# A change to a kernel

A Trainium2 kernel in raw Bass. Each change is traced through the code before it is run; then its result is given, and at the end why.

## The inputs

From the reference program:

~~~python
D_MODEL = 1024
BATCH = 1
SEQ = 512
DEPTH = 1
HEAD_DIM = 64
FOX_HEADS = 8
FOX_W = FOX_HEADS * HEAD_DIM
CONV_WIDTH = 512
CONV_K = 3
NSA_HEADS = 8
NSA_KV_GROUPS = 2
NSA_W = NSA_HEADS * HEAD_DIM
NSA_KV_W = NSA_KV_GROUPS * HEAD_DIM
CMP_LEN = 32
CMP_STRIDE = 16
SEL_LEN = 64
SEL_TOP = 16
WIN = 512
Q_BLOCK = 128
D_FF = 2816
FFN_CONV_K = 3
N_BRANCH = 3
EPS = 1e-6
NEG_INF = -1e30
FORCE_BONUS = 1e4
IN_SIZES = (D_MODEL, D_MODEL, D_MODEL,
            FOX_W, FOX_W, FOX_W, FOX_HEADS,
            CONV_WIDTH, CONV_WIDTH, CONV_WIDTH,
            NSA_W,
            NSA_KV_W, NSA_KV_W,
            NSA_KV_W, NSA_KV_W,
            NSA_KV_W, NSA_KV_W,
            NSA_HEADS * 3)
IN_DIM = sum(IN_SIZES)
FOX_F_OFFSET = 3 * D_MODEL + 3 * FOX_W
kernel_name = 'hybrid_fox_shortconv_nsa_block'
~~~

The reference program's inputs, by name, type and shape:

~~~text
x: float32 [1, 512, 1024]
norm_mix_g: float32 [1, 1024]
w_in: float32 [1, 1024, 7456]
b_in: float32 [1, 7456]
cmp_pe_k: float32 [1, 32, 64]
cmp_w1_k: float32 [1, 2048, 64]
cmp_w2_k: float32 [1, 64, 64]
cmp_pe_v: float32 [1, 32, 64]
cmp_w1_v: float32 [1, 2048, 64]
cmp_w2_v: float32 [1, 64, 64]
sc_conv_w: float32 [1, 3, 512]
w_br_a: float32 [1, 512, 1024]
w_br_b: float32 [1, 512, 1024]
w_br_c: float32 [1, 512, 1024]
w_o: float32 [1, 1024, 1024]
norm_ffn_g: float32 [1, 1024]
w_up: float32 [1, 1024, 5632]
ffn_conv_w: float32 [1, 3, 2816]
w_down: float32 [1, 2816, 1024]
norm_final_g: float32 [1024]
~~~

## The kernel

This version passes the check below. Parts that the changes do not touch are left out, as marked.

~~~python
import concourse.bass as bass
from concourse import mybir
from contextlib import ExitStack
D_MODEL = 1024
SEQ = 512
HEAD_DIM = 64
FOX_HEADS = 8
NSA_HEADS = 8
BR_W = 512
D_FF = 2816
CMP_LEN = 32
CMP_STRIDE = 16
EPS = 1e-6
NEG = -8e30
SCALE = HEAD_DIM ** -0.5
P128 = 128
KT = D_MODEL // P128
QT = SEQ // P128
FT = D_FF // P128
PAIRS = FOX_HEADS // 2
CH = KT * P128
O_GA, O_GB, O_GC = 0, D_MODEL, 2 * D_MODEL
O_FQ = 3 * D_MODEL
O_FK = O_FQ + BR_W
O_FV = O_FK + BR_W
O_FF = O_FV + BR_W
O_CB = O_FF + FOX_HEADS
O_CC = O_CB + BR_W
O_CX = O_CC + BR_W
O_NQ = O_CX + BR_W
O_KC = O_NQ + BR_W
O_VC, O_KS, O_VS, O_KW, O_VW = (O_KC + P128 * n for n in range(1, 6))
O_NG = O_VW + P128
C_GATE = 0
C_FQ, C_FK = 24, 28
C_CB, C_CC, C_CX = 32, 36, 40
C_NQ = 44
C_NK = 48
C_SC = 52
C_GMIX, C_GFFN = 64, 72
C_PEK = 80
N_COLS1 = C_PEK + CMP_LEN
C_FFN = 0
C_PEV = 3 * FT
# ... lines 45 to 49 left out
N_FOX, T_FOX = 7, 7
N_CMP, T_CMP = N_FOX + 6 * PAIRS, T_FOX + 6 * PAIRS
N_NSA, T_NSA = N_CMP + 2, T_CMP + 2
N_MIX, T_MIX = N_NSA + 8 * PAIRS, T_NSA + 10 * PAIRS
N_WO, T_WO = N_MIX + 6, T_MIX + 10
N_UP, T_UP = N_WO + 8, T_WO + 8
N_DN, T_DN = N_UP + 2 * FT, T_UP + 2 * FT
N_END = N_DN + FT - 1
NSA_TILES = (0, 1, 2, 3, 5, 6, 7, 9)
Z_FOX = (1, 1)
Z_CMP = tuple(z + 3 * PAIRS for z in Z_FOX)
Z_NSA = tuple(z + 1 for z in Z_CMP)
Z_MIX = tuple(z + 5 * PAIRS for z in Z_NSA)
Z_WO = tuple(z + 5 for z in Z_MIX)
Z_UP = tuple(z + 4 for z in Z_WO)
MIX_ORDER = (("gc", 6), ("yc", 0), ("yc", 2), ("gc", 7), ("yc", 4), ("yc", 6))
BLK = 32
N_BLK = SEQ // CMP_STRIDE
CZ_W = 2 * N_BLK + 2
P_LEN = [P128 * (i + 1) for i in range(QT)]
P_OFF = [0, 128, 384, 768]
P_ALL = sum(P_LEN)
T_LEN = [SEQ - P128 * j for j in range(QT)]
T_OFF = [0, 512, 1024, 896]
def hybrid_block(nc, x, norm_mix_g, w_in, b_in, cmp_pe_k, cmp_w1_k, cmp_w2_k, cmp_pe_v, cmp_w1_v,
                 cmp_w2_v, sc_conv_w, w_br_a, w_br_b, w_br_c, w_o, norm_ffn_g, w_up, ffn_conv_w,
                 w_down, norm_final_g, out):
    F = mybir.dt.float32
    R = mybir.dt.float32r
    ACT = mybir.ActivationFunctionType
    ALU = mybir.AluOpType
    AX = mybir.AxisListType
# ... lines 82 to 85 left out
    with ExitStack() as ctx:
        def sb(name, shape, dt=F, scope=ctx):
            return scope.enter_context(nc.sbuf_tensor(name, shape, dt))
        def sem(name):
            return ctx.enter_context(nc.semaphore(name))
# ... lines 91 to 100 left out
        ident = sb("ident", [P128, P128])
# ... lines 102 to 109 left out
        with ExitStack() as s:
            x_in = sb("x_in", [P128, QT, D_MODEL], F, s)
            x_n = sb("x_n", [P128, QT, D_MODEL], F, s)
        with ExitStack() as s:
            v_f = sb("v_f", [P128, QT, BR_W], F, s)
            v2_f = sb("v2_f", [P128, QT, 2, P128], F, s)
        with ExitStack() as s:
            x2_t = sb("x2_t", [P128, QT, D_MODEL], F, s)
        br_hi = sb("br_hi", [P128, 2 * PAIRS, SEQ], R)
        with ExitStack() as s:
            x2_b = sb("x2_b", [P128, QT * D_MODEL], F, s)
        br_lo = sb("br_lo", [P128, 2 * PAIRS, SEQ], R)
        att = ExitStack()
        q_hi = sb("q_hi", [P128, SEQ], R, att)
        q_lo = sb("q_lo", [P128, SEQ], R, att)
        nk_hi = sb("nk_hi", [P128, 4, SEQ], R, att)
        nk_lo = sb("nk_lo", [P128, 4, SEQ], R, att)
        vn = sb("vn", [P128, 2, 2, QT, P128], R, att)
        with ExitStack() as s:
            rows1 = sb("rows1", [N_COLS1, P128], F, s)
# ... lines 130 to 183 left out
            g_a = sb("g_a", [P128, SEQ], F, s)
            g_b = sb("g_b", [P128, SEQ], F, s)
            alibi = sb("alibi", [P128, 2, SEQ], F, s)
            o_s = sb("o_s", [P128, SEQ], F, s)
            o_t = sb("o_t", [P128, SEQ], F, s)
        att.close()
        ffn = ExitStack()
        x2 = sb("x2", [P128, KT, SEQ], F, ffn)
        with ExitStack() as s:
            x_r = sb("x_r", [P128, QT, D_MODEL], F, s)
        act_hi = sb("act_hi", [P128, FT, SEQ], R, ffn)
        act_lo = sb("act_lo", [P128, FT, SEQ], R, ffn)
        x_sq = sb("x_sq", [P128, SEQ], F, ffn)
        x_acc = sb("x_acc", [P128, SEQ], F, ffn)
        rstd = sb("rstd", [P128, SEQ], F, ffn)
        u_t = sb("u_t", [P128, SEQ + 2], F, ffn)
        u_c = sb("u_c", [P128, SEQ], F, ffn)
        v_t = sb("v_t", [P128, SEQ], F, ffn)
        g_out = sb("g_out", [P128, D_MODEL], F, ffn)
        ffn.close()
        S = [ctx.enter_context(nc.psum_tensor(f"s_bank{n}", [P128, SEQ], F)) for n in range(5)]
        O = ctx.enter_context(nc.psum_tensor("o_bank", [P128, SEQ], F))
        Z = [ctx.enter_context(nc.psum_tensor(f"z_bank{n}", [P128, SEQ], F)) for n in range(2)]
        banks = [*S, O, *Z]
        x2_dram = nc.dram_tensor("x2_scratch", [SEQ, D_MODEL], F, kind="Internal").ap()
        cum_dram = nc.dram_tensor("cum_scratch", [FOX_HEADS, SEQ], F, kind="Internal").ap()
# ... lines 210 to 252 left out
        o_saved = sem("o_saved"); o_sum = sem("o_sum"); o_mid = sem("o_mid")
        cz_ready = sem("cz_ready"); hid_done = sem("hid_done"); hid_ready = sem("hid_ready"); sel_ready = sem("sel_ready"); hid_sum = sem("hid_sum")
        gelu_done = sem("gelu_done")
        cmp_done = sem("cmp_done"); cmp_hi = sem("cmp_hi"); cmp_lo = sem("cmp_lo")
        c_scored = sem("c_scored"); c_step = sem("c_step"); c_exp = sem("c_exp")
        c_ready = sem("c_ready"); c_t = sem("c_t"); c_t_hi = sem("c_t_hi"); c_t_lo = sem("c_t_lo")
        alibi_ready = sem("alibi_ready"); alibi_scaled = sem("alibi_scaled")
        mix_done = sem("mix_done"); gb_used = sem("gb_used")
        mix_hi = sem("mix_hi"); mix_lo = sem("mix_lo")
        xr_loaded = sem("xr_loaded"); xr_t = sem("xr_t"); xr_copied = sem("xr_copied");
        xg_hi = sem("xg_hi"); xg_lo = sem("xg_lo"); sq_done = sem("sq_done"); acc_done = sem("acc_done")
        ss_done = sem("ss_done"); rs_sqrt = sem("rs_sqrt"); rs_ready = sem("rs_ready")
        u_ready = sem("u_ready"); u_w2 = sem("u_w2"); u_step = sem("u_step"); u_silu = sem("u_silu")
        uv_done = sem("uv_done"); act_hi_done = sem("act_hi_done"); act_lo_done = sem("act_lo_done")
        down_done = sem("down_done"); x2_turned = sem("x2_turned"); x2_stored = sem("x2_stored"); x2_loaded = sem("x2_loaded")
        last_loaded = sem("last_loaded"); last_hi_done = sem("last_hi_done"); last_lo_done = sem("last_lo_done")
        y_added = sem("y_added"); y_sqd = sem("y_sqd"); y_ms = sem("y_ms"); y_sqrt = sem("y_sqrt"); y_rs = sem("y_rs")
        g_loaded = sem("g_loaded")
        y_gained = sem("y_gained"); y_low = sem("y_low"); y_high = sem("y_high"); y_stored = sem("y_stored")
# ... lines 272 to 274 left out
        N_CONST = 17
        x_bank = [S[4], O, Z[0], S[3], S[0], S[1], S[2], Z[1]]
        v2_bank = x_bank[0:QT]
        def pt_part(tile, b):
            if b < 4:
                return tile[:, b // 2, SEQ * (b % 2):SEQ * (b % 2) + SEQ], S[b][:, :]
            return tile[:, :, 2 * SEQ:P_ALL], S[4][:, :].rearrange("p (a q) -> p a q", a=2)
# ... lines 282 to 286 left out
        def _(sp):
            def view(slot, k):
                return raw[:, slot, :].rearrange("p (k m) -> p k m", k=k)
            def raw_free(n):
                if not isinstance(n, int) or n >= 2:
                    sp.wait_ge(lo_split, n - 1)
            def load8(n, slot, src, col):
                raw_free(n)
                for h in range(2):
                    sp.dma_start(view(slot, KT)[:, 4 * h:4 * h + 4, :],
                                 src[:, 4 * h:4 * h + 4, ds(col, P128)]).then_inc(raw_loaded[slot], 16)
            def load_nq(n, slot, t):
                raw_free(n)
                for g in range(2):
                    sp.dma_start(view(slot, KT)[:, :, 64 * g:64 * g + 64],
                                 w_k[:, :, ds(O_NQ + 256 * g + HEAD_DIM * t, HEAD_DIM)]).then_inc(raw_loaded[slot], 16)
            def load_ab(n, slot, m):
                raw_free(n)
                for b in range(2):
                    sp.dma_start(view(slot, KT)[:, 4 * b:4 * b + 4, :],
                                 w_br[b].rearrange("(k p) n -> p k n", p=P128)[:, :, ds(P128 * m, P128)]) \
                        .then_inc(raw_loaded[slot], 16)
# ... lines 309 to 313 left out
            for t in range(QT):
                sp.dma_start(x_in[:, t, :], x_v[:, t, :]).then_inc(x_loaded[t], 16)
            def load_v2(n, logits):
                k0, k1 = V2_K[n]
                to = raw[:, n % 2, 0:V2_W * (k1 - k0)].rearrange("p (k m) -> p k m", m=V2_W)
                if logits:
                    cols, done = ((V2_V, O_FF, FOX_HEADS), (V2_V + FOX_HEADS, O_NG, 3 * NSA_HEADS)), lg_loaded[n]
                else:
                    cols, done = ((0, O_VS, P128), (P128, O_VW, P128)), raw_loaded[n % 2]
                for c, o, m in cols:
                    sp.dma_start(to[:, :, c:c + m], w_k[:, k0:k1, o:o + m]).then_inc(done, 16)
# ... lines 325 to 335 left out
            def load_v(n):
                raw_free(n)
                for kk in range(2):
                    sp.dma_start(view(n % 2, 2)[:, kk, :], w_k[:, 2 * (n - N_V2) + kk, O_FV:O_FF]).then_inc(raw_loaded[n % 2], 16)
# ... lines 340 to 364 left out
                def load_w1(b):
                    for g in range(2):
                        for h in range(2):
                            sp.dma_start(w1[64 * g:64 * g + 64, b, ds(4 * i, 4), h, :],
                                         (cmp_w1_k, cmp_w1_v)[b][0].rearrange("(h r d) m -> h d r m", h=2, d=HEAD_DIM)[h, :, ds(4 * i, 4), :]) \
                                .then_inc(w1_loaded, 16)
# ... lines 371 to 398 left out
            def load_yc(n, m):
                raw_free(n)
                for g in range(2):
                    sp.dma_start(view(n % 2, 4)[64 * g:64 * g + 64, :, :],
                                 w_br[2].rearrange("(g t d) n -> g d t n", g=2, d=HEAD_DIM)[g, :, :, P128 * m:P128 * (m + 2)]) \
                        .then_inc(raw_loaded[n % 2], 16)
            n = N_MIX
            for step in MIX_ORDER:
                if step[0] == "yc":
                    load_yc(n, step[1])
                else:
                    load8(n, n % 2, w_k, O_GC + P128 * step[1])
                n += 1
                if step == ("yc", 2):
                    sp.wait_ge(pv_done, 2 * PAIRS + 1)
                    for t in range(QT):
                        sp.dma_start(x_r[:, t, :], x_v[:, t, :]).then_inc(xr_loaded, 16)
            for m in range(KT):
                load8(n, n % 2, wo_k, P128 * m)
                n += 1
            def load_up(i):
                load8(N_UP + 2 * i, 1, up_k, P128 * i)
                load8(N_UP + 2 * i + 1, 0, up_k, D_FF + P128 * i)
            for i in range(3):
                load_up(i)
            sp.wait_ge(x2_turned, KT)
            by_block = x2_dram.rearrange("t c -> (t c)").rearrange("(j n a i) -> a j n i", j=BLK, n=P128, a=4)
            for a in range(4):
                sp.dma_start(by_block[a], x2_b[BLK * a:BLK * a + BLK, :].rearrange("p (n i) -> p n i", i=BLK)).then_inc(x2_stored, 16)
            for i in range(3, 6):
                load_up(i)
# ... lines 430 to 434 left out
            def load_down(n, slot, j):
                raw_free(n)
                for h in range(2):
                    sp.dma_start(view(slot, 2)[:, h, :], w_down[ds(P128 * j, P128), BR_W * h:BR_W * h + BR_W]) \
                        .then_inc(raw_loaded[slot], 16)
            load_down(N_DN, 1, 0)
            load_down(N_DN + 1, 0, 1)
            sp.wait_ge(tile_done, T_DN)
            sp.dma_start(last_raw[:, :], w_down[P128 * (FT - 1):P128 * FT, :]).then_inc(last_loaded, 16)
            with sp.Fori(1, FT // 2 - 1) as i:
                load_down(N_DN + 2 * i, 1, 2 * i)
                load_down(N_DN + 2 * i + 1, 0, 2 * i + 1)
            load_down(N_END - 1, (N_END - 1) % 2, FT - 2)
            sp.dma_start(g_out[:, :], norm_final_g.rearrange("(a n) -> a n", a=1).to_broadcast([P128, D_MODEL])).then_inc(g_loaded, 16)
            out_v = out[0].rearrange("(t p) n -> p t n", p=P128)
            for t in range(QT):
# ... lines 451 to 456 left out
        def _(pool):
            def split_lo(slot, n, wide=CH):
                pool.wait_ge(hi_split, n + 1)
                pool.tensor_tensor(w_lo[:, slot, 0:wide], raw[:, slot, 0:wide], w_hi[:, slot, 0:wide].bitcast(F), ALU.subtract) \
                    .then_inc(lo_split, 1)
            pool.memset(rows1[:, HEAD_DIM:P128], 0.0).then_inc(rows_zero, 1)
            pool.memset(rows2[:, HEAD_DIM:P128], 0.0).then_inc(rows_zero, 1)
            pool.memset(ident[:, :], 0.0).then_inc(consts, 1)
            pool.memset(ones[:, :], 1.0).then_inc(consts, 1)
            pool.wait_ge(consts, 1)
# ... lines 467 to 490 left out
            def split_lo_v2(n):
                split_lo(n % 2, n, V2_W * (V2_K[n][1] - V2_K[n][0]))
# ... lines 493 to 522 left out
            pool.wait_ge(pv_done, PAIRS + 1)
            pool.wait_ge(conv_lo, PAIRS + 1)
            pool.wait_ge(cmp_done, 2)
            for a in range(2):
                pool.iota(alibi[:, a, :], [[1, SEQ]], base=P128 - SEQ, channel_multiplier=-1,
                          allow_small_or_imprecise_dtypes=True).then_inc(alibi_ready, 1)
            pool.wait_ge(alibi_ready, 2)
            pool.affine_select(out=alibi[:, :, :], in_=alibi[:, :, :], compare_op=ALU.is_ge, fill=64 * NEG,
                               base=SEQ - P128, pattern=[[0, 2], [-1, SEQ]], channel_multiplier=1).then_inc(alibi_ready, 1)
            with pool.Fori(0, (N_END - 1 - N_NSA - 2) // 2) as i:
                split_lo(1, N_NSA + 2 * i + 2)
                split_lo(0, N_NSA + 2 * i + 3)
            pool.wait_ge(last_hi_done, 1)
            pool.tensor_tensor(last_lo[:, :], last_raw[:, :], last_hi[:, :].bitcast(F), ALU.subtract).then_inc(last_lo_done, 1)
            split_lo(1, N_END - 1)
        @block.tensor
        def _(pe):
            def mm3(out, w, r, first, last):
                pe.matmul(out, w[0], r[0], start=first, stop=False)
                pe.matmul(out, w[0], r[1], start=False, stop=False)
                return pe.matmul(out, w[1], r[0], start=False, stop=last)
            def wt(slot, k, k_tiles=KT, m=0):
                wide = CH // k_tiles
                o = k * wide + m
                return w_hi[:, slot, o:o + P128], w_lo[:, slot, o:o + P128]
            def project(slot, z, n, z_count, act=(h_hi, h_lo), ready=None):
                pe.wait_ge(z_free[z], z_count)
                pe.wait_ge(lo_split, n + 1)
                for k in range(KT):
                    if ready:
                        pe.wait_ge(ready, k + 1)
                    mm = mm3(Z[z][:, :], wt(slot, k), (act[0][:, k, :], act[1][:, k, :]), k == 0, k == KT - 1)
                mm.then_inc(tile_done, 1)
            def branch(slot, z, n, z_count, br, k0):
                pe.wait_ge(z_free[z], z_count)
                pe.wait_ge(lo_split, n + 1)
                for k in range(PAIRS):
                    mm = mm3(Z[z][:, :], wt(slot, k0 + k), (br_hi[:, br + k, :], br_lo[:, br + k, :]), k == 0, k == PAIRS - 1)
                mm.then_inc(tile_done, 1)
            def scores(kh, kl, pair, saved=None):
                def qk(heads, i, place):
                    for part in range(3):
                        for a in heads:
                            rows, toks = slice(64 * a, 64 * a + 64), slice(P128 * i, P128 * i + P128)
                            bank, col = place[a]
                            mm = pe.matmul(S[bank][:, col:col + P_LEN[i]], (q_hi, q_hi, q_lo)[part][rows, toks],
                                           (kh, kl, kh)[part][rows, 0:P_LEN[i]], start=(part == 0), stop=(part == 2))
                            if part == 2 and i != 2:
                                mm.then_inc(a1_scored if heads == (0,) else scored, 1)
                if saved is None:
                    qk((0,), 1, {0: (0, 0)})
# ... lines 574 to 582 left out
                def pt(a, j, bank, col):
                    for i in range(j, QT):
                        mm = pe.transpose(S[bank][:, col + P128 * (i - j):col + P128 * (i - j + 1)],
                                          p_f[:, a, P_OFF[i] + P128 * j:P_OFF[i] + P128 * (j + 1)], ident[:, :])
                    return mm
# ... lines 588 to 594 left out
            def product(v, pair, first, last):
                for b, tiles in enumerate((((0, 0),), ((0, 1), (0, 3)), ((1, 0),), ((1, 1), (1, 3)), ((0, 2), (1, 2)))):
                    pe.wait_ge(pt_lo_done, 5 * pair + b + 1 + 1)
                    for a, j in tiles:
                        o = T_OFF[j]
                        to = (O, S[0])[a][:, P128 * j:SEQ]
                        pe.matmul(to, v[:, a, j, :], pt_hi[:, a, o:o + T_LEN[j]], start=first[a] and j == 0, stop=False)
                        mm = pe.matmul(to, v[:, a, j, :], pt_lo[:, a, o:o + T_LEN[j]], start=False, stop=last[a] and j == 2)
                return mm
            for done in (pv_done, c_t):
                pe.sem_inc(done, 1)
            def x_tile(k, t):
                return pe.transpose(x_bank[k][:, P128 * t:P128 * t + P128], x_n[:, t, P128 * k:P128 * k + P128], ident[:, :])
# ... lines 608 to 742 left out
                    pe.wait_ge(o_lo_done, 2 * PAIRS + 1)
                    for mt in range(2):
                        pe.wait_ge(z_free[tau % 2], Z_MIX[tau % 2] + tau // 2)
                        for k in range(PAIRS):
                            mm = mm3(Z[tau % 2][:, :], wt(n % 2, k, 4, P128 * mt), (c_hi[:, k, :], c_lo[:, k, :]),
                                     k == 0, k == PAIRS - 1)
                        mm.then_inc(tile_done, 1)
                        tau += 1
                n += 1
            pe.wait_ge(xr_loaded, 16 * QT)
            for m in range(KT):
                if m >= 4:
                    pe.wait_ge(xr_copied, m - 3)
                for t in range(QT):
                    mm = pe.transpose(S[m % 4][:, P128 * t:P128 * t + P128], x_r[:, t, P128 * m:P128 * m + P128], ident[:, :])
                mm.then_inc(xr_t, 1)
                project((N_WO + m) % 2, m % 2, N_WO + m, Z_WO[m % 2] + m // 2, (br_hi, br_lo),
                        None if m else mix_lo)
            project(1, 0, N_UP, Z_UP[0], ready=xg_lo)
            pe.wait_ge(acc_done, KT)
            pe.matmul(S[4][:, :], ones[:, :], x_acc[:, :], start=True, stop=True).then_inc(ss_done, 1)
            project(0, 1, N_UP + 1, Z_UP[1])
            with pe.Fori(1, FT) as i:
                project(1, 0, N_UP + 2 * i, Z_UP[0] + i)
                project(0, 1, N_UP + 2 * i + 1, Z_UP[1] + i)
            def down(j, t, h, whi, wlo, first, last):
                toks, cols = slice(P128 * t, P128 * t + P128), slice(BR_W * h, BR_W * h + BR_W)
                return mm3(banks[2 * t + h][:, :], (act_hi[:, j, toks], act_lo[:, j, toks]), (whi[:, cols], wlo[:, cols]), first, last)
            for j in range(FT - 2):
# ... lines 772 to 774 left out
                for t in range(QT):
                    for h in range(2):
                        if j == 0 and t == QT - 1:
                            pe.wait_ge(z_free[h], Z_UP[h] + FT)
                        mm = down(j, t, h, w_hi[:, n % 2, :], w_lo[:, n % 2, :], j == 0, False)
                mm.then_inc(tile_done, 1)
            n = N_END - 1
            pe.wait_ge(lo_split, n + 1)
            pe.wait_ge(last_lo_done, 1)
            pe.wait_ge(act_lo_done, FT + 1)
            for t in range(QT):
                for h in range(2):
                    down(FT - 2, t, h, w_hi[:, n % 2, :], w_lo[:, n % 2, :], False, False)
                    down(FT - 1, t, h, last_hi, last_lo, False, True).then_inc(down_done, 1)
        @block.scalar
        def _(act):
            def split_hi(slot, n, tiles):
                act.wait_ge(raw_loaded[slot], 32 * (n // 2) + 32)
                wide = CH
                if n < N_V2:
                    act.wait_ge(lg_loaded[n], 32)
                    wide = V2_W * (V2_K[n][1] - V2_K[n][0])
                if tiles:
                    act.wait_ge(tile_done, tiles)
                act.activation(w_hi[:, slot, 0:wide], raw[:, slot, 0:wide], ACT.Copy).then_inc(hi_split, 1)
            def split_hi_in_loop(slot, loads, tiles):
                act.wait_ge(raw_loaded[slot], 32 * loads)
                act.wait_ge(tile_done, tiles)
                act.activation(w_hi[:, slot, :], raw[:, slot, :], ACT.Copy).then_inc(hi_split, 1)
            def evac_hi(dst, src, done, bias=0.0):
                act.activation(dst, src, ACT.Identity, bias=bias).then_inc(done, 1)
            def exponentials(pair, a):
                act.wait_ge(neg_ready, pair + 1)
                for i in range(QT):
                    t = p_f[:, a, P_OFF[i]:P_OFF[i] + P_LEN[i]]
                    act.activation(t, t, ACT.Exp, bias=neg_mx[:, a, i:i + 1], accum_out=p_sum[:, a, i:i + 1]).then_inc(exp_done, 1)
            def pt_high(pair):
                for b in range(5):
                    act.wait_ge(pt_ready, 5 * pair + b + 1)
                    dst, src = pt_part(pt_hi, b)
                    act.activation(dst, src, ACT.Copy).then_inc(pt_hi_done, 1)
            act.wait_ge(eps_ready, 1)
            act.activation(act_cell[:, 0:1], eps_c[:, :], ACT.Sqrt)
            for t in range(QT):
                act.wait_ge(x_loaded[t], 16)
                act.activation(x_n[:, t, :], x_in[:, t, :], ACT.Square, accum_out=stat[:, 0, t:t + 1]).then_inc(x_ss, 1)
                act.wait_ge(x_ss, t + 1)
                act.activation(stat[:, 2, t:t + 1], stat[:, 0, t:t + 1], ACT.Sqrt, bias=eps_c[:, :], scale=1.0 / D_MODEL).then_inc(x_sqrt, 1)
# ... lines 823 to 853 left out
            def gate_c(m, z, tiles):
                act.wait_ge(tile_done, tiles)
                act.activation(g_c[:, m, :], Z[z][:, :], ACT.Tanh, bias=half_b[:, 16 + m:17 + m], scale=0.5).then_inc(z_free[z], 1)
            def fox_q(i):
                act.wait_ge(tile_done, T_FOX + 6 * i + 1)
                evac_hi(q_hi[:, :], Z[0][:, :], q_hi_done, cols1[:, ds(C_FQ + i, 1)])
                split_hi_in_loop(1, 3 * i + 5, T_FOX + 6 * i + 1)
            def fox_pair(i, last):
                T, L = T_FOX + 6 * i, 3 * i
# ... lines 863 to 907 left out
            def nsa_q(i):
                T, L = T_NSA + 10 * i, 4 * i + N_NSA // 2
                act.wait_ge(tile_done, T + 1)
                evac_hi(q_hi[:, :], Z[0][:, :], q_hi_done, cols1[:, ds(C_NQ + i, 1)])
                split_hi_in_loop(1, L + 2, T + 1)
# ... lines 913 to 919 left out
            def nsa_pair(i, first):
                T, L = T_NSA + 10 * i, 4 * i + N_NSA // 2
# ... lines 922 to 925 left out
                def tanh_gate(dst, z, col):
                    act.activation(dst, Z[z][:, :], ACT.Tanh, bias=half_b[:, col], scale=0.5).then_inc(z_free[z], 1)
# ... lines 928 to 941 left out
                act.wait_ge(c_t, i + 1 + 1)
                act.activation(c_pt_hi[:, :], O[0:64, :], ACT.Copy).then_inc(c_t_hi, 1)
                act.wait_ge(z_free[1], z1 + 2)
                act.wait_ge(tile_done, T + 6)
                tanh_gate(g_a[:, :], 1, ds(2 * i + 1, 1))
                split_hi_in_loop(1, L + 4, T + 6)
                act.wait_ge(pv_s_done, i + 1)
                act.activation(o_s[:, :], S[0][:, :], ACT.Copy).then_inc(o_saved, 1)
                exponentials(PAIRS + 2 * i + 1, 0)
                exponentials(PAIRS + 2 * i + 1, 1)
# ... lines 952 to 959 left out
                act.wait_ge(pv_done, PAIRS + i + 1 + 1)
                act.activation(c_hi[0:64, i, :], O[0:64, :], ACT.Copy).then_inc(o_hi_done, 1)
                act.wait_ge(o_sum, 2 * i + 1)
                act.activation(c_hi[64:P128, i, :], o_s[64:P128, :], ACT.Copy).then_inc(o_hi_done, 1)
            nsa_pair(0, True)
            with act.Fori(1, PAIRS) as i:
                nsa_pair(i, False)
            def mix_high(m):
                act.wait_ge(mix_done, m + 1)
                act.activation(br_hi[:, m, :], mix[:, m, :], ACT.Copy, scale=0.5).then_inc(mix_hi, 1)
            n, tau = N_MIX, 0
            pending = []
# ... lines 972 to 978 left out
                    tau += 1
                else:
                    tau += 2
                    pending = [m, m + 1]
                n += 1
            for mt in pending:
                mix_high(mt)
            for m in range(KT):
                split_hi((N_WO + m + 1) % 2, N_WO + m + 1, T_WO + m)
                act.wait_ge(xr_t, m + 1)
                act.activation(x2[:, m, :], S[m % 4][:, :], ACT.Copy).then_inc(xr_copied, 1)
                act.wait_ge(z_free[m % 2], Z_WO[m % 2] + m // 2 + 1)
                act.activation(h_hi[:, m, :], x2[:, m, :], ACT.Copy, scale=cols1[:, C_GFFN + m:C_GFFN + m + 1]).then_inc(xg_hi, 1)
            split_hi((N_UP + 1) % 2, N_UP + 1, T_UP)
            act.wait_ge(ss_done, 1)
            act.activation(rstd[:, :], S[4][:, :], ACT.Sqrt, bias=eps_c[:, :], scale=1.0 / D_MODEL).then_inc(rs_sqrt, 1)
            act.activation(act_cell[:, 3:4], eps_c[:, :], ACT.Silu)
            def up_pair(i):
                T, L = T_UP + 2 * i, i + N_UP // 2
                split_hi_in_loop(1, L + 2, T + 1)
                act.wait_ge(u_ready, i + 1)
                act.wait_ge(act_lo_done, i + 1)
                act.activation(u_c[:, :], u_t[:, 2:SEQ + 2], ACT.Copy, scale=cols2[:, ds(C_FFN + 2 * FT + i, 1)]).then_inc(u_w2, 1)
                act.wait_ge(u_step, 2 * i + 2 + 1)
                act.activation(u_c[:, :], u_c[:, :], ACT.Silu).then_inc(u_silu, 1)
                split_hi_in_loop(0, L + 3, T + 2)
                act.wait_ge(uv_done, i + 1)
                act.activation(act_hi[:, i, :], u_c[:, :], ACT.Copy).then_inc(act_hi_done, 1)
            with act.Fori(0, FT) as i:
                up_pair(i)
            T, L = T_DN, N_DN // 2
# ... lines 1010 to 1012 left out
            act.wait_ge(last_loaded, 16)
            act.activation(last_hi[:, :], last_raw[:, :], ACT.Copy).then_inc(last_hi_done, 1)
            split_hi(1, N_END - 1, T_DN + FT - 3)
            act.activation(act_cell[:, 4:5], eps_c[:, :], ACT.Sqrt)
            def square(t, h):
                act.wait_ge(y_added, 2 * t + h + 1)
                act.activation(x2[:, 2 * t + h, :], y_out[:, t, BR_W * h:BR_W * h + BR_W], ACT.Square, accum_out=stat[:, h, t:t + 1]).then_inc(y_sqd, 1)
            def root(t):
                act.wait_ge(y_ms, t + 1)
                act.wait_ge(y_sqd, 2 * t + 2)
                act.activation(stat[:, 3, t:t + 1], stat[:, 1, t:t + 1], ACT.Sqrt, bias=stat[:, 2, t:t + 1], scale=1.0 / D_MODEL).then_inc(y_sqrt, 1)
            def scale_low(t):
                act.wait_ge(y_gained, t + 1)
                act.wait_ge(y_rs, t + 1)
                act.activation(y_out[:, t, 0:BR_W], y_out[:, t, 0:BR_W], ACT.Copy, scale=stat[:, 3, t:t + 1]).then_inc(y_low, 1)
            for t in range(QT):
                square(t, 0)
# ... lines 1030 to 1035 left out
        def _(dve):
            def sub_lo(dst, src, bias, hi, done):
                dve.scalar_tensor_tensor(dst, src, bias, hi.bitcast(F), ALU.add, ALU.subtract).then_inc(done, 1)
            def pt_low(pair):
                for b in range(5):
                    dve.wait_ge(pt_hi_done, 5 * pair + b + 1)
                    if b == 0:
                        dve.wait_ge(pt_ready, 5 * pair + 5)
                    dst, src = pt_part(pt_lo, b)
                    hi, _ = pt_part(pt_hi, b)
                    dve.tensor_tensor(dst, src, hi.bitcast(F), ALU.subtract).then_inc(pt_lo_done, 1)
            score_at = {(0, 3): (4, 0, 1), (1, 3): (2, 0, 2), (0, 2): (1, 0, 3), (0, 0): (1, P_LEN[2], 3),
                        (1, 2): (3, 0, 4), (1, 0): (3, P_LEN[2], 4), (0, 1): (0, 0, 5), (1, 1): (0, P_LEN[1], 5)}
            def mask_tile(a, i, k0, k1, bias, top):
                bank, col, _ = score_at[a, i]
                return dve.tensor_tensor_reduce(p_f[:, a, P_OFF[i] + k0:P_OFF[i] + k1], S[bank][:, col + k0:col + k1],
                                                bias, SCALE, -3e38, ALU.add, ALU.max, top)
            def wait_scores(pair, a, i):
                n = score_at[a, i][2]
                if (a, i) in ((0, 3), (0, 2), (1, 3), (1, 2), (0, 1)):
                    dve.wait_ge(scored, 5 * pair + n)
                    dve.memset(wait_cell[:, n - 1:n], 0.0)
            def invert(pair, a):
                dve.wait_ge(exp_done, 8 * pair + 4 * a + 4)
                dve.reciprocal(p_inv[:, a, :], p_sum[:, a, :]).then_inc(inv_ready, 1)
            def normalise(a):
                for i in range(QT):
                    t = p_f[:, a, P_OFF[i]:P_OFF[i] + P_LEN[i]]
                    op = dve.tensor_scalar(t, t, p_inv[:, a, i:i + 1], None, ALU.mult)
                op.then_inc(normed, 1)
# ... lines 1066 to 1113 left out
            def fox_q_lo(i):
                dve.wait_ge(q_hi_done, i + 1)
                sub_lo(q_lo[:, :], Z[0][:, :], cols1[:, ds(C_FQ + i, 1)], q_hi[:, :], z_free[0])
            def fox_pair(i, last):
                T = T_FOX + 6 * i
# ... lines 1119 to 1196 left out
            with dve.Fori(0, PAIRS) as i:
                T = T_NSA + 10 * i
                z0, z1 = Z_NSA[0] + 5 * i, Z_NSA[1] + 5 * i
                def softmax_scores(pair):
                    for a, t in score_at:
                        wait_scores(pair, a, t)
                        op = mask_tile(a, t, 0, P_LEN[t], alibi[:, a, SEQ - P_LEN[t]:SEQ], mx[:, a, t:t + 1])
                    op.then_inc(masked, 1)
                    dve.wait_ge(masked, pair + 1 + 1)
                    dve.tensor_scalar(neg_mx[:, :, :], mx[:, :, :], -1.0, None, ALU.mult).then_inc(neg_ready, 1)
                def gated_norm(pair, br):
                    for a in range(2):
                        invert(pair, a)
                        dve.wait_ge(inv_ready, 4 * pair - 2 * PAIRS + 2 * a + 1)
                        g = gates[:, br, 4 * a:4 * a + 4, :][:, ds(i, 1), :].rearrange("p h t -> p (h t)")
                        dve.tensor_tensor(p_inv[:, a, :], p_inv[:, a, :], g, ALU.mult).then_inc(inv_ready, 1)
                        dve.wait_ge(inv_ready, 4 * pair - 2 * PAIRS + 2 * a + 2)
                        normalise(a)
# ... lines 1215 to 1241 left out
                def gated(m, t, z_a, z_b):
                    dve.wait_ge(z_free[1], z_a)
                    dve.wait_ge(tile_done, t + 1)
                    dve.scalar_tensor_tensor(mix[:, m, :], g_a[:, :], 1.0, Z[1][:, :], ALU.add, ALU.mult).then_inc(z_free[1], 1)
                    dve.wait_ge(z_free[0], z_b)
                    dve.wait_ge(tile_done, t + 2)
                    dve.scalar_tensor_tensor(g_b[:, :], g_b[:, :], 1.0, Z[0][:, :], ALU.add, ALU.mult).then_inc(z_free[0], 1)
                    dve.wait_ge(z_free[1], z_a + 1)
                    dve.wait_ge(z_free[0], z_b + 1)
                    dve.tensor_tensor(mix[:, m, :], mix[:, m, :], g_b[:, :], ALU.add).then_inc(gb_used, 1)
                gated(2 * i, T + 3, z1 + 1, z0 + 2)
                pt_low(PAIRS + 2 * i)
# ... lines 1254 to 1266 left out
                dve.wait_ge(o_saved, i + 1)
                dve.tensor_tensor(o_s[low, :], S[0][low, :], o_s[low, :], ALU.add).then_inc(o_sum, 1)
                dve.tensor_tensor(o_t[low, :], S[0][top, :], o_s[top, :], ALU.add).then_inc(o_sum, 1)
                dve.wait_ge(o_hi_done, 2 * PAIRS + 2 * i + 1)
                dve.tensor_tensor(c_lo[top, i, :], O[top, :], c_hi[top, i, :].bitcast(F), ALU.subtract).then_inc(o_mid, 1)
# ... lines 1272 to 1276 left out
                dve.wait_ge(o_sum, 2 * i + 2)
                dve.tensor_tensor(c_lo[low, i, :], o_t[low, :], c_lo[low, i, :].bitcast(F), ALU.add).then_inc(o_lo_done, 1)
            tau = 0
            for kind, m in MIX_ORDER:
# ... lines 1281 to 1283 left out
                for mt in (m, m + 1):
# ... lines 1285 to 1287 left out
                    g = g_c[:, mt, :]
                    dve.scalar_tensor_tensor(g, g, 1.0, Z[z][:, :], ALU.add, ALU.mult).then_inc(z_free[z], 1)
                    dve.wait_ge(z_free[z], Z_MIX[z] + tau // 2 + 1)
                    dve.tensor_tensor(mix[:, mt, :], mix[:, mt, :], g, ALU.add).then_inc(mix_done, 1)
                    tau += 1
                for mt in (m, m + 1):
                    dve.wait_ge(mix_hi, mt + 1)
                    dve.scalar_tensor_tensor(br_lo[:, mt, :], mix[:, mt, :], 0.5, br_hi[:, mt, :].bitcast(F),
                                             ALU.mult, ALU.subtract).then_inc(mix_lo, 1)
            for m in range(KT):
                z = m % 2
                dve.wait_ge(xr_copied, m + 1)
                dve.wait_ge(tile_done, T_WO + m + 1)
                dve.tensor_tensor(x2[:, m, :], Z[z][:, :], x2[:, m, :], ALU.add).then_inc(z_free[z], 1)
                dve.wait_ge(z_free[z], Z_WO[z] + m // 2 + 1)
                dve.wait_ge(xg_hi, m + 1)
                dve.scalar_tensor_tensor(h_lo[:, m, :], x2[:, m, :], cols1[:, C_GFFN + m:C_GFFN + m + 1], h_hi[:, m, :].bitcast(F),
                                         ALU.mult, ALU.subtract).then_inc(xg_lo, 1)
                if m:
                    dve.wait_ge(acc_done, m)
                sq = x_sq if m else x_acc
                dve.tensor_tensor(sq[:, :], x2[:, m, :], x2[:, m, :], ALU.mult).then_inc(sq_done if m else acc_done, 1)
                if m:
                    dve.wait_ge(sq_done, m)
                    dve.tensor_tensor(x_acc[:, :], x_acc[:, :], x_sq[:, :], ALU.add).then_inc(acc_done, 1)
            dve.memset(u_t[:, 0:2], 0.0).then_inc(rs_ready, 1)
            dve.wait_ge(rs_sqrt, 1)
            dve.reciprocal(rstd[:, :], rstd[:, :]).then_inc(rs_ready, 1)
            for m in range(KT):
                dve.transpose(x2_b[:, :].rearrange("p (b m i) -> p m b i", m=KT, i=BLK)[:, m, :, :],
                              x2[:, m, :].rearrange("p (j b) -> p b j", j=BLK)).then_inc(x2_turned, 1)
            dve.wait_ge(rs_ready, 2)
            with dve.Fori(0, FT) as i:
                T = T_UP + 2 * i
                dve.wait_ge(u_step, 2 * i + 1)
                dve.wait_ge(tile_done, T + 1)
                dve.tensor_tensor(u_t[:, 2:SEQ + 2], Z[0][:, :], rstd[:, :], ALU.mult).then_inc(z_free[0], 1)
                dve.wait_ge(z_free[0], Z_UP[0] + i + 1)
                dve.memset(u_t[:, 0:2], 0.0).then_inc(u_ready, 1)
                dve.wait_ge(u_w2, i + 1)
                for tap in (1, 0):
                    dve.scalar_tensor_tensor(u_c[:, :], u_t[:, tap:SEQ + tap], cols2[:, ds(C_FFN + FT * tap + i, 1)], u_c[:, :],
                                             ALU.mult, ALU.add).then_inc(u_step, 1)
                    dve.wait_ge(u_step, 2 * i + 2 - tap + 1)
                dve.wait_ge(tile_done, T + 2)
# ... lines 1333 to 1338 left out
            def add_residual(t, h):
                cols = slice(BR_W * h, BR_W * h + BR_W)
                dve.wait_ge(down_done, 2 * t + h + 1)
                dve.tensor_tensor(y_out[:, t, cols], banks[2 * t + h][:, :], x2_t[:, t, cols], ALU.add).then_inc(y_added, 1)
            def gain_low(t):
                dve.wait_ge(y_sqd, 2 * t + 1)
                dve.tensor_scalar(stat[:, 2, t:t + 1], stat[:, 0, t:t + 1], 1.0 / D_MODEL, EPS, ALU.mult, ALU.add).then_inc(y_ms, 1)
                dve.tensor_tensor(y_out[:, t, 0:BR_W], y_out[:, t, 0:BR_W], g_out[:, 0:BR_W], ALU.mult).then_inc(y_gained, 1)
            def scale_high(t):
                dve.wait_ge(y_sqrt, t + 1)
                dve.reciprocal(stat[:, 3, t:t + 1], stat[:, 3, t:t + 1]).then_inc(y_rs, 1)
                dve.wait_ge(y_rs, t + 1)
                dve.scalar_tensor_tensor(y_out[:, t, BR_W:D_MODEL], y_out[:, t, BR_W:D_MODEL], stat[:, 3, t:t + 1], g_out[:, BR_W:D_MODEL],
                                         ALU.mult, ALU.mult).then_inc(y_high, 1)
# ... lines 1353 to 1361 left out
_INS = ["x", "norm_mix_g", "w_in", "b_in", "cmp_pe_k", "cmp_w1_k", "cmp_w2_k", "cmp_pe_v", "cmp_w1_v",
        "cmp_w2_v", "sc_conv_w", "w_br_a", "w_br_b", "w_br_c", "w_o", "norm_ffn_g", "w_up", "ffn_conv_w",
        "w_down", "norm_final_g"]
def kernel(**inputs):
# ... lines 1366 to 1371 left out
    for name in _INS:
        a = np.ascontiguousarray(inputs[name])
        arrays[f"in_{name}"] = a
        args.append(nc.dram_tensor(f"in_{name}", a.shape, mybir.dt.from_np(a.dtype), kind="ExternalInput").ap())
    out = nc.dram_tensor("out_0", (1, SEQ, D_MODEL), mybir.dt.float32, kind="ExternalOutput").ap()
# ... lines 1377 to 1380 left out
~~~

## The check

Each version is built for the chip and then run in the instruction-level simulator with its race detector on. The run must end, and the outputs must be finite and agree with the reference within bounds. A version can fail by a data race, a semaphore race, a deadlock, NaN or inf, wrong values, a read of memory that it has not written, or a refusal by the build. The simulator fills memory that was never written with NaN and refuses most reads of bytes that still belong to an earlier tile. The race detector takes semaphore waits and drains, with what follows from them, as order. Queue order serves between TensorE's matmuls and transposes, except in the row-tile case below; on another engine it does not order a compute instruction's write after an earlier compute instruction's read, whatever the distance. It also counts as data races, when nothing orders them, two engines on one PSUM bank and 32-partition quadrant, reads included; two matmuls from different row tiles of one tiling mode into one bank and quadrant; and two Pool instructions in which different Q7 cores both read or both write the same 16 partitions, the cores being counted from each operand's start partition. A wait on an engine's compute instruction covers its earlier compute instructions. Most reads of SBUF or PSUM bytes last written under another tensor's name are refused, padding included.

## Change 1, to the kernel above

~~~diff
--- before.py
+++ after.py
@@ -190,10 +190,10 @@
         ffn = ExitStack()
         x2 = sb("x2", [P128, KT, SEQ], F, ffn)
         with ExitStack() as s:
-            x_r = sb("x_r", [P128, QT, D_MODEL], F, s)
+            x_b = sb("x_b", [P128, QT * D_MODEL], F, s)
         act_hi = sb("act_hi", [P128, FT, SEQ], R, ffn)
         act_lo = sb("act_lo", [P128, FT, SEQ], R, ffn)
-        x_sq = sb("x_sq", [P128, SEQ], F, ffn)
+        x_sq = sb("x_sq", [P128, 2, SEQ], F, ffn)
         x_acc = sb("x_acc", [P128, SEQ], F, ffn)
         rstd = sb("rstd", [P128, SEQ], F, ffn)
         u_t = sb("u_t", [P128, SEQ + 2], F, ffn)
@@ -259,7 +259,7 @@
         alibi_ready = sem("alibi_ready"); alibi_scaled = sem("alibi_scaled")
         mix_done = sem("mix_done"); gb_used = sem("gb_used")
         mix_hi = sem("mix_hi"); mix_lo = sem("mix_lo")
-        xr_loaded = sem("xr_loaded"); xr_t = sem("xr_t"); xr_copied = sem("xr_copied");
+        xb_loaded = sem("xb_loaded"); xb_turned = sem("xb_turned")
         xg_hi = sem("xg_hi"); xg_lo = sem("xg_lo"); sq_done = sem("sq_done"); acc_done = sem("acc_done")
         ss_done = sem("ss_done"); rs_sqrt = sem("rs_sqrt"); rs_ready = sem("rs_ready")
         u_ready = sem("u_ready"); u_w2 = sem("u_w2"); u_step = sem("u_step"); u_silu = sem("u_silu")
@@ -411,8 +411,10 @@
                 n += 1
                 if step == ("yc", 2):
                     sp.wait_ge(pv_done, 2 * PAIRS + 1)
-                    for t in range(QT):
-                        sp.dma_start(x_r[:, t, :], x_v[:, t, :]).then_inc(xr_loaded, 16)
+                    by_block = x[0].rearrange("t c -> (t c)").rearrange("(j n a i) -> a j n i", j=BLK, n=P128, a=4)
+                    for a in range(4):
+                        sp.dma_start(x_b[BLK * a:BLK * a + BLK, :].rearrange("p (n i) -> p n i", i=BLK), by_block[a]) \
+                            .then_inc(xb_loaded, 16)
             for m in range(KT):
                 load8(n, n % 2, wo_k, P128 * m)
                 n += 1
@@ -529,9 +531,20 @@
             pool.wait_ge(alibi_ready, 2)
             pool.affine_select(out=alibi[:, :, :], in_=alibi[:, :, :], compare_op=ALU.is_ge, fill=64 * NEG,
                                base=SEQ - P128, pattern=[[0, 2], [-1, SEQ]], channel_multiplier=1).then_inc(alibi_ready, 1)
-            with pool.Fori(0, (N_END - 1 - N_NSA - 2) // 2) as i:
+            with pool.Fori(0, (N_WO - N_NSA - 2) // 2) as i:
                 split_lo(1, N_NSA + 2 * i + 2)
                 split_lo(0, N_NSA + 2 * i + 3)
+            split_lo(N_WO % 2, N_WO)
+            split_lo((N_WO + 1) % 2, N_WO + 1)
+            for m in range(KT):
+                split_lo((N_WO + m + 2) % 2, N_WO + m + 2)
+                if m:
+                    pool.wait_ge(sq_done, m + 1)
+                    pool.wait_ge(acc_done, m - 1)
+                    pool.tensor_tensor(x_acc[:, :], x_acc[:, :], x_sq[:, m % 2, :], ALU.add).then_inc(acc_done, 1)
+            with pool.Fori(0, (N_END - 1 - N_UP - 2) // 2) as i:
+                split_lo(1, N_UP + 2 * i + 2)
+                split_lo(0, N_UP + 2 * i + 3)
             pool.wait_ge(last_hi_done, 1)
             pool.tensor_tensor(last_lo[:, :], last_raw[:, :], last_hi[:, :].bitcast(F), ALU.subtract).then_inc(last_lo_done, 1)
             split_lo(1, N_END - 1)
@@ -749,17 +762,11 @@
                         mm.then_inc(tile_done, 1)
                         tau += 1
                 n += 1
-            pe.wait_ge(xr_loaded, 16 * QT)
             for m in range(KT):
-                if m >= 4:
-                    pe.wait_ge(xr_copied, m - 3)
-                for t in range(QT):
-                    mm = pe.transpose(S[m % 4][:, P128 * t:P128 * t + P128], x_r[:, t, P128 * m:P128 * m + P128], ident[:, :])
-                mm.then_inc(xr_t, 1)
                 project((N_WO + m) % 2, m % 2, N_WO + m, Z_WO[m % 2] + m // 2, (br_hi, br_lo),
                         None if m else mix_lo)
             project(1, 0, N_UP, Z_UP[0], ready=xg_lo)
-            pe.wait_ge(acc_done, KT)
+            pe.wait_ge(acc_done, KT - 1)
             pe.matmul(S[4][:, :], ones[:, :], x_acc[:, :], start=True, stop=True).then_inc(ss_done, 1)
             project(0, 1, N_UP + 1, Z_UP[1])
             with pe.Fori(1, FT) as i:
@@ -985,10 +992,11 @@
                 mix_high(mt)
             for m in range(KT):
                 split_hi((N_WO + m + 1) % 2, N_WO + m + 1, T_WO + m)
-                act.wait_ge(xr_t, m + 1)
-                act.activation(x2[:, m, :], S[m % 4][:, :], ACT.Copy).then_inc(xr_copied, 1)
                 act.wait_ge(z_free[m % 2], Z_WO[m % 2] + m // 2 + 1)
                 act.activation(h_hi[:, m, :], x2[:, m, :], ACT.Copy, scale=cols1[:, C_GFFN + m:C_GFFN + m + 1]).then_inc(xg_hi, 1)
+                if m > 2:
+                    act.wait_ge(acc_done, m - 2)
+                act.activation(x_sq[:, m % 2, :] if m else x_acc[:, :], x2[:, m, :], ACT.Square).then_inc(sq_done, 1)
             split_hi((N_UP + 1) % 2, N_UP + 1, T_UP)
             act.wait_ge(ss_done, 1)
             act.activation(rstd[:, :], S[4][:, :], ACT.Sqrt, bias=eps_c[:, :], scale=1.0 / D_MODEL).then_inc(rs_sqrt, 1)
@@ -1296,26 +1304,22 @@
                                              ALU.mult, ALU.subtract).then_inc(mix_lo, 1)
             for m in range(KT):
                 z = m % 2
-                dve.wait_ge(xr_copied, m + 1)
+                if m == 0:
+                    dve.wait_ge(xb_loaded, 16 * 4)
+                dve.transpose(x2[:, m, :].rearrange("p (j b) -> p b j", j=BLK),
+                              x_b[:, :].rearrange("p (b m i) -> p m b i", m=KT, i=BLK)[:, m, :, :]).then_inc(xb_turned, 1)
+                dve.wait_ge(xb_turned, m + 1)
                 dve.wait_ge(tile_done, T_WO + m + 1)
                 dve.tensor_tensor(x2[:, m, :], Z[z][:, :], x2[:, m, :], ALU.add).then_inc(z_free[z], 1)
                 dve.wait_ge(z_free[z], Z_WO[z] + m // 2 + 1)
                 dve.wait_ge(xg_hi, m + 1)
                 dve.scalar_tensor_tensor(h_lo[:, m, :], x2[:, m, :], cols1[:, C_GFFN + m:C_GFFN + m + 1], h_hi[:, m, :].bitcast(F),
                                          ALU.mult, ALU.subtract).then_inc(xg_lo, 1)
-                if m:
-                    dve.wait_ge(acc_done, m)
-                sq = x_sq if m else x_acc
-                dve.tensor_tensor(sq[:, :], x2[:, m, :], x2[:, m, :], ALU.mult).then_inc(sq_done if m else acc_done, 1)
-                if m:
-                    dve.wait_ge(sq_done, m)
-                    dve.tensor_tensor(x_acc[:, :], x_acc[:, :], x_sq[:, :], ALU.add).then_inc(acc_done, 1)
+                dve.transpose(x2_b[:, :].rearrange("p (b m i) -> p m b i", m=KT, i=BLK)[:, m, :, :],
+                              x2[:, m, :].rearrange("p (j b) -> p b j", j=BLK)).then_inc(x2_turned, 1)
             dve.memset(u_t[:, 0:2], 0.0).then_inc(rs_ready, 1)
             dve.wait_ge(rs_sqrt, 1)
             dve.reciprocal(rstd[:, :], rstd[:, :]).then_inc(rs_ready, 1)
-            for m in range(KT):
-                dve.transpose(x2_b[:, :].rearrange("p (b m i) -> p m b i", m=KT, i=BLK)[:, m, :, :],
-                              x2[:, m, :].rearrange("p (j b) -> p b j", j=BLK)).then_inc(x2_turned, 1)
             dve.wait_ge(rs_ready, 2)
             with dve.Fori(0, FT) as i:
                 T = T_UP + 2 * i
~~~

### Trace

1. Hunks in order.
- Allocations: `x_r` becomes `x_b` `[128, 4096]`, also 16 KiB per partition. `x_sq` becomes `[128, 2, 512]`, 2 KiB more.
- Semaphores: `xr_loaded`, `xr_t` and `xr_copied` go; `xb_loaded` and `xb_turned` come.
- SP: four blocked loads of `x` into `x_b`.
- Pool: one `Fori` is cut into a loop, two single splits, eight splits with seven adds into `x_acc`, and a loop.
- PE: transposes into `S[0..3]` and their waits go; `acc_done` is awaited at `KT - 1`.
- ACT: the copy from `S` goes; a Square into `x_sq` or `x_acc` comes, counted by `sq_done`.
- DVE: a transpose from `x_b` into `x2` comes; the squares and sums go; the transposes into `x2_b` move from after `rs_sqrt` into the `m` loop.

2. Space. The `ffn` stack was 16 + 44 + 44 + 2 + 2 + 2 + 2 + 2 + 2 + 4 KiB plus 8 bytes, and grows by 2 KiB. The persistent buffers and the rival `att` stack are largely in lines left out, so no total can be formed. The growth is small.

3. Block load. Does `x_b` undo to token order? `by_block` indexes t*1024 + c as j, n, a, i with i of 32, a of 4, n of 128 and j of 32. One j step is 128*4*32 = 16384 elements, i.e. 16 tokens. Partition 32a + j gets, at n*32 + i, element j*16384 + n*128 + a*32 + i. Here n = 8*(token in 16) + m, so the channel is 128m + 32a + i. The view `p (b m i) -> p m b i` takes b of 16, m of 8 and i of 32. Each 32x32 block (b fixed) has rows j and columns i; transposed, row i holds j at token 16j + b, and the target `p (j b) -> p b j` is exactly that. Partition 32a + i is the channel within tile m. The mapping is the inverse of the existing store, and the values agree.

4. Are the `x_b` bytes free and later reused safely? SP waits `pv_done, 2 * PAIRS + 1` before loading, as for `x_r` at the same place. DVE waits `xb_loaded` 64, the sum of four loads, so no partial count can meet it. `act_hi` overlays `x_b`; ACT writes it after `uv_done`, which follows all DVE transposes, so that wait covers them.

5. Pool counts. N_FOX = 7, N_CMP = 31, N_NSA = 33, N_MIX = 65, N_WO = 71, N_UP = 79, N_DN = 123, N_END = 144. The first loop has (71 - 35)//2 = 18 trips: n = 35, 36 first, 53, 54 in the middle, 69, 70 last. Then 71 (slot 1) and 72 (slot 0), then 73 to 80 with slots 1, 0, ..., 0. The last loop has (143 - 81)//2 = 31 trips, 81 to 142. Then 143 follows. No split is lost and the slot parity holds.

6. Do Pool and ACT wait in a ring? Pool at m splits 73 + m, whose `hi_split` comes at the head of ACT trip m + 1. It then needs `sq_done` m + 1, from ACT trip m. ACT trip m waits `acc_done` m - 2 for m > 2. For m = 3: `acc_done` 1 comes from Pool m = 1, which needs split 74, made at the head of ACT trip 2. For m = 7: `acc_done` 5 needs Pool m = 5 and split 78, from ACT trip 6. Pool m = 7 needs split 80, made after the ACT loop at `tile_done` T_UP, which PE reaches without it. No ring.

7. Sum operands. Square m = 0 writes `x_acc`; Pool m = 1 waits `sq_done` 2, which covers it. Slot 1 is rewritten at m = 3 after `acc_done` 1, and slot 0 at m = 4 after `acc_done` 2. Pool m waits `acc_done` m - 1 before rereading `x_acc`. PE waits 7, and seven adds are made. Pool takes SBUF operands only. This closes at `pe.wait_ge(acc_done, KT - 1)`.

8. `x2` reads and writes. DVE waits `xb_turned` m + 1 before adding. ACT waits `z_free` before reading `x2[:, m, :]`. Nothing rewrites that slice meanwhile. Closed for this part.

9. The moved transposes. Which bytes is `x2_b`? After `br_hi`, a scope allocates `x2_b` `[128, 4096]` and closes; `br_lo` `[P128, 8, 512]` is allocated next. Both take 16 KiB per partition at the same stack position, so `x2_b` and `br_lo` are the same bytes.

10. Who reads `br_lo` then? PE: `project((N_WO + m) % 2, ..., (br_hi, br_lo), ...)` for m = 0 to 7, each reading all eight k slices of `br_lo`. Before the change, the `x2_b` writes stood behind `dve.wait_ge(rs_sqrt, 1)`. That comes from ACT after `ss_done`, from a PE matmul issued after all eight projections. That chain kept the bytes free.

11. First trip now. DVE m = 0 waits `tile_done` T_WO + 1, adds, waits `z_free[0]` and `xg_hi` 1, writes `h_lo`, then writes `x2_b` for block m = 0. `xg_hi` 1 comes from ACT after `split_hi(0, 72, T_WO)` and `z_free[0]`; neither waits on projection 1. So does anything hold this write until projection 1 has read `br_lo`? Projection 1 waits `z_free[1]` at Z_WO[1] and `lo_split` 73. It increments `tile_done` to T_WO + 2, which DVE awaits only in trip 1. No wait orders the pair in either direction.

12. Extent of the overlap. The m = 0 target is p, b, i at b*256 + i, 32 floats out of every 256 across all 4096. Each `br_lo` slice k is 512 floats, so every slice has two struck runs. Every projection reads struck bytes.

13. Middle trip. Projection 3 waits `z_free[1]` at Z_WO[1] + 1, given by the DVE add of trip 1, which follows transpose 0. So projection 3 certainly reads `br_lo` bytes last written as `x2_b`, a refused read on its own and a wrong product. Projection 2 waits only the add of trip 0, before transpose 0, and is unordered too. On the last trip, projection 7 stands behind transpose 4.

14. Does the x2 store have its source? SP waits `x2_turned, KT` and eight increments come. That side is fine; only the time of writing is wrong.

15. Weighing. Two faults share one cause. The race of DVE's m = 0 transpose into `x2_b` against PE's reads of `br_lo` in projections 1 and 2 holds on every schedule and is met first. The foreign-name read is certain at projection 3, and possible earlier if a matmul of projection 1 or 2 reads after the write. Wrong values would follow. The forecast is a data race over `x2_b` and `br_lo`, with the refused read as its nearest rival.

Verdict before the run: it fails with a data race (chance of passing: 3 in 100).

### Result

The version failed with a data race.

~~~text
RaceCondition: Single-core race (core 0)
WRITE(x2_b) without proper synchronization with prior op READ(br_lo) which is PE instruction #2632, but this WRITE is only synchronized with PE instructions through #2630.
Prior Instruction I-2511 :  PE Matmult out=[dt.float32@z_bank1_set:[[512, 128], [1, 512]]] in=[dt.float32r@br_lo_set:[[4096, 128], [1, 512]], dt.float32r@w_hi_set:[[2048, 128], [1, 128]]] start_tensor_calc=False stop_tensor_calc=False tile_size=(128, 128) tile_position=(0, 0) 
Current Instruction I-5070 : DVE StreamTranspose out=[dt.float32@x2_b_set:[[4096, 128], [256, 16], [1, 32]]] in=[dt.float32@x2_set:[[4096, 128], [1, 16], [16, 32]]]  update:S[x2_turned]++1
~~~

## Trying a fix

Step 11 found this fault: the DVE write I-5070 is the m = 0 transpose into `x2_b`. The prior I-2511, PE #2632, reads `br_lo` for `z_bank1`, consistent with projection 1. Ordering reaches only #2630. Every transpose must follow projection 7, already awaited by trip 7's `tile_done`.

~~~diff
--- before.py
+++ after.py
@@ -1316,4 +1316,5 @@
                 dve.scalar_tensor_tensor(h_lo[:, m, :], x2[:, m, :], cols1[:, C_GFFN + m:C_GFFN + m + 1], h_hi[:, m, :].bitcast(F),
                                          ALU.mult, ALU.subtract).then_inc(xg_lo, 1)
+            for m in range(KT):
                 dve.transpose(x2_b[:, :].rearrange("p (b m i) -> p m b i", m=KT, i=BLK)[:, m, :, :],
                               x2[:, m, :].rearrange("p (j b) -> p b j", j=BLK)).then_inc(x2_turned, 1)
~~~

The transposes get their own loop after trip 7, whose wait for `tile_done` T_WO + 8 covers every projection's read of `br_lo`. They still precede `rs_sqrt`, eight `x2_turned` increments remain, and every `x2` slice is already awaited through `z_free`. No new semaphore or buffer is needed. The remaining risk is a fault the race hid, in the Pool sums or in overlays whose buffers are partly unprinted; the counts recheck cleanly. Chance of passing: 88 in 100.

The patched version passed the check.

The pass confirms the order under the simulator; the patched version was not run on a chip. The patch cures the fault. It gives up running the transposes between the trips, but keeps them ahead of `dve.wait_ge(rs_sqrt, 1)` in DVE's program order. "Every transpose must follow projection 7" holds only while `x2_b` shares the bytes of `br_lo`; a separate place for `x2_b` would also do, if space allows.

## Why change 1 failed

The deciding rule is the check's: only waits and drains, with what follows from them, order engines. The Trainium skill, "Trainium Architecture — The Big Picture", likewise calls unsynchronised concurrent access to the same memory a real hazard. Before the change, `dve.wait_ge(rs_sqrt, 1)` protected these bytes. A chip would be harmed: by the code, projection 3 follows transpose 0 and multiplies overwritten values.

The trace in hindsight. The forecast was right. Steps 9 to 11 decided it. The recount agrees: 18 and 31 Pool loop trips, splits 71 to 80 between them, seven adds, and two struck runs in each `br_lo` slice. Step 2 formed no total because allocations are left out, and step 4 rested on `uv_done`, whose increment is not printed. The pass settles space, the Pool and ACT waits, the blocked load and the values for the simulator, since the patch moves only the transposes into `x2_b`. The refused read of step 13 was not reached, as the race stopped the version first. In the patched version `x2_b` still shares the bytes, but all eight projections have read `br_lo` before the first transpose writes.

To carry over. When a write into a scoped buffer is moved earlier, find each tensor allocated over the same bytes and check that the waits and drains now before the write cover that tensor's earlier reads and writes on every engine.
